# A change to a kernel

A Trainium2 kernel in raw Bass. Each change is traced through the code before it is run; then its result is given, and at the end why.

## The inputs

From the reference program:

~~~python
D_MODEL = 1024
BATCH = 1
SEQ = 512
DEPTH = 1
CTX_LEN = 256
GRID_W = 64
HEAD_DIM = 128
N_Q_HEADS = D_MODEL // HEAD_DIM
N_KV_HEADS = N_Q_HEADS // 4
GQA_GROUP = N_Q_HEADS // N_KV_HEADS
ROPE_AXIS_DIM = HEAD_DIM // 2
ROPE_THETA = 10000.0
Q_BLOCK = 128
CONV_DIM = D_MODEL
CONV_WIDTH = 31
PEER_HEADS = 8
PEER_N_KEYS = 128
PEER_EXPERTS = PEER_N_KEYS * PEER_N_KEYS
PEER_TOPK = 16
PEER_KEY_DIM = 256
PEER_HALF = PEER_KEY_DIM // 2
PEER_CHUNK = 128
N_MOD = 6
EPS = 1e-6
Q_W = N_Q_HEADS * HEAD_DIM
KV_W = N_KV_HEADS * HEAD_DIM
IN_SPLITS = (Q_W, Q_W + KV_W, Q_W + 2 * KV_W, Q_W + 2 * KV_W + 2 * CONV_DIM, Q_W + 2 * KV_W + 2 * CONV_DIM + D_MODEL)
IN_W = IN_SPLITS[-1] + D_MODEL
DEPTH_2 = 2
CHUNK = 64
CONV_CH = 512
CONV_WIDTH_2 = 3
GLA_HEADS = 4
GLA_DK = 64
GLA_DV = 128
GLA_KW = GLA_HEADS * GLA_DK
GLA_VW = GLA_HEADS * GLA_DV
GATE_RANK = 16
GATE_NORMALIZER = 16.0
GATE_LOG_MIN = -1.0
MIX_WIDTH = CONV_CH + GLA_VW
D_FF = 2816
N_EXPERTS = 8
TOP_K = 2
def setup_inputs(seed=0):
    out = dict(first_inputs(seed))
    for name, value in second_inputs(seed + 1).items():
        if name != "x":
            out[name + "_2"] = value
    return out
def setup_inputs(seed=0):
    import zlib
    import numpy as np
    out = dict(_drawn_inputs(seed))
    spreads = {}
    factors = {'ctx': 3.351,
     'b_mod': 2.731,
     'q_norm_g': 8.0,
     'k_norm_g': 8.0,
     'conv_b': 7.305,
     'conv_ln_b': 8.0,
     'gk_b_2': 8.0,
     'gla_norm_w_2': 8.0}
    for name, (base, spread) in spreads.items():
        noise = np.random.default_rng([zlib.crc32(name.encode()), seed]).standard_normal(out[name].shape)
        drawn = base * np.exp(spread * noise) if base else spread * noise
        out[name] = __import__('jax').numpy.asarray(drawn.astype(out[name].dtype))
    for name, factor in factors.items():
        out[name] = (out[name] * factor).astype(out[name].dtype)
    return out
~~~

## The kernel

This version passes the check below. Parts that the changes do not touch are left out, as marked.

~~~python
from contextlib import ExitStack, contextmanager
import numpy as np
import concourse.bass as bass
from concourse import mybir
F32 = mybir.dt.float32
U32 = mybir.dt.uint32
I32 = mybir.dt.int32
F32R = mybir.dt.float32r
ACT = mybir.ActivationFunctionType
ALU = mybir.AluOpType
AX = mybir.AxisListType
ds = bass.ds
P = 128
D = 1024
KT = D // P
T = 512
TT = T // P
# ... lines 18 to 25 left out
PH, PTOP, PKEYS = 8, 16, 128
NCAND = PTOP * PTOP
PSEL = PH * PTOP
GH, GDK, GDV, GCH = 4, 64, 128, 64
# ... lines 30 to 38 left out
ROW_SLOTS = 4
# ... lines 40 to 42 left out
SINGLES = BLOCKS - 2 * DOUBLES
FC = 2 * P
# ... lines 45 to 51 stand in the diff
W_IN_BETWEEN = (3, 2, 3, 2, 3, 2, 3, 6)
W_IN_PARTS = [(c, part, sum(W_IN_BETWEEN[:c]) + part - 2) for c in range(8) for part in range(2 + W_IN_BETWEEN[c])]
W_IN_ORDER = [8, 9, 10, 11] + [W_IN_OTHERS[other] if part > 1 else 20 + c - 8 * part for c, part, other in W_IN_PARTS]
W_IN2_ORDER = [t for c in range(4) for t in (4 + c, 8 + c)] + list(range(4)) + list(range(12, 24))
# ... lines 56 to 59 left out
MOE_SLOTS = STEPS
# ... lines 61 to 64 left out
    at = 0
# ... lines 66 to 77 left out
    at = 0
# ... lines 79 to 86 left out
        self.sem, self.base = sem, 0
    def at(self, n):
        return self.base + n
    def close(self, n):
        self.base += n
# ... lines 92 to 98 left out
class Program:
# ... lines 100 to 104 left out
        self.used = 0
    def sb(self, name, shape, dt=F32, scope=None):
        return (scope or self.ctx).enter_context(self.nc.sbuf_tensor(name, shape, dt))
    def ps(self, name, shape, dt=F32):
        return self.ctx.enter_context(self.nc.psum_tensor(name, shape, dt))
# ... lines 110 to 114 left out
        at, _ = VECTORS[name]
        return self.vectors[:, ds(at + i, n)]
    def const(self, name, rows=P, a=0, b=None):
        at, w = CONSTS[name]
        return self.consts[0:rows, at + a:at + (w if b is None else b)]
    def issue(self, sp, upto):
        upto = min(upto, sum(ap.shape[0] for ap in self.stream))
        while self.issued < upto:
# ... lines 123 to 128 left out
            first, index = self.issued, self.issued - at
            width = ap.shape[2]
            def group(turn):
                for j in range(SLOTS):
                    free = first + SLOTS * turn + j - SLOTS + 1
                    if not (isinstance(free, int) and free <= 0):
                        sp.wait_ge(self.slab_used, free)
                    sp.dma_start(self.ring[j][:, 0:width], ap[ds(index + SLOTS * turn + j, 1)].rearrange("a p n -> (a p) n")
                                 ).then_inc(self.landed[j], 16)
# ... lines 138 to 234 left out
        nc, squares = self.nc, self.squares
# ... lines 236 to 239 left out
        root, inv = self.stat[:, 0, 0:width], self.stat[:, 1, 0:width]
# ... lines 241 to 333 left out
    def spin(self, pe, n, at=None):
# ... lines 335 to 347 left out
        at = slice(k * P, (k + 1) * P)
# ... lines 349 to 368 left out
        landed, dotted = self.sig(f"row_slab_landed{j}"), self.sig("row_dotted")
# ... lines 370 to 373 left out
        landed, dotted = self.sig(f"row_slab_landed{n % ROW_SLOTS}"), self.sig("row_dotted")
        dve.wait_ge(landed.sem, landed.at(16 * (n // ROW_SLOTS + 1)))
        at = s.mring[n % ROW_SLOTS]
# ... lines 377 to 388 left out
        at = layer * NMOD
# ... lines 390 to 410 left out
        place = lambda i: s.gates[:, 2 * i:2 * i + 2, :].rearrange("p a n -> p (a n)")
# ... lines 412 to 445 left out
            def slab(i):
                pe.wait_ge(self.landed[i % SLOTS], 16 * (i // SLOTS + 1))
                for k in range(KT):
                    mm = pe.matmul(mods[:, 2 * i:2 * i + 2], self.wslab(i % SLOTS, k), s.conds[:, 2 * k:2 * k + 2], start=k == 0, stop=k == KT - 1)
                mm.then_inc(self.slab_used, 1)
# ... lines 451 to 465 left out
            def inverse(n):
                src, squares, width = sources[n]
                dve.wait_ge(rooted.sem, rooted.at(n + 1))
                dve.reciprocal(inverses[n], roots[n]).then_inc(inverted.sem, 1)
# ... lines 470 to 500 left out
        def close():
            for signal, n in ((squared, 2 * KT), (summed, 2), (rooted, 2), (inverted, 2), (scaled, 2 * KT), (normed, KT), (context, KT),
                              (cooked, 2), (ready, 1), (conded, 16), (awake, 3)):
                signal.close(n)
            for signal in rows:
                signal.close(16)
# ... lines 507 to 509 left out
        free, tapped, kept = self.sig("gate_slot_free"), self.sig("tapped"), self.sig("conv_kept")
# ... lines 511 to 571 left out
                def keep(c):
                    act.wait_ge(tapped.sem, tapped.at(TAPS * (c + 1)))
                    act.activation(s.conv[:, c, :], self.side[:, c % 2, :], ACT.Copy).then_inc(kept.sem, 1)
# ... lines 575 to 635 left out
        root, inv, mean = self.stat[:, 0, :], self.stat[:, 1, :], self.side[:, 2, :]
# ... lines 637 to 691 left out
        for signal in (centred, squared, scaled, normed):
# ... lines 693 to 700 left out
    def attend(self, s):
# ... lines 702 to 704 left out
        lined, spread, normed, ranked = sig("diagonal"), sig("side_ready"), sig("h_normed"), sig("cond_ready")
        scored, topped, biased = sig("scored"), sig("topped"), sig("biased")
        powered, inverse, probable = sig("powered"), sig("inverse"), sig("probable")
        flipped, moved_a, moved_b = sig("flipped"), sig("moved_a"), sig("moved_b")
        weighted, kept = sig("weighted"), sig("kept")
        scale = float(P) ** -0.5
        TILES = HEADS * TT
        KEYS = KV_HEADS * TT + KV_HEADS * CTX // P
        flat = lambda tile: tile.rearrange("p a n -> p (a n)")
        sums = self.side[:, 0, 0:KEYS + TILES]
# ... lines 715 to 754 left out
                def weigh(head):
                    g = head // GROUP
                    pe.wait_ge(moved_a.sem, moved_a.at(TT * (head + 1)))
                    pe.wait_ge(moved_b.sem, moved_b.at(TT * (head + 1)))
                    if head:
                        pe.wait_ge(kept.sem, kept.at(head))
                    for st in range(ST):
                        mm = pe.matmul(self.side[:, 2, :], s.v[:, st, g * P:(g + 1) * P], s.pt[:, head % 2, st, :], start=st == 0, stop=st == ST - 1)
                    mm.then_inc(weighted.sem, 1)
# ... lines 764 to 810 left out
                def exponentials(n):
                    act.wait_ge(biased.sem, biased.at(n + 1))
                    if n >= 2:
                        act.wait_ge(flipped.sem, flipped.at(n - 1))
                    act.activation(s.p[:, n % 2, :], scores(n), ACT.Exp, bias=s.bias[:, n:n + 1], scale=s.scale[:, n:n + 1],
                                   accum_out=s.total[:, n:n + 1]).then_inc(powered.sem, 1)
# ... lines 817 to 822 left out
                def keep(head):
                    act.wait_ge(weighted.sem, weighted.at(head + 1))
                    act.activation(s.o[:, head, :], self.side[:, 2, :], ACT.Copy).then_inc(kept.sem, 1)
# ... lines 826 to 908 left out
        for signal in (scored, topped, biased, powered, inverse, probable, flipped, moved_a, moved_b):
# ... lines 910 to 924 left out
    def mix_out(self, s):
# ... lines 926 to 929 left out
        with self.nc.Block() as block:
# ... lines 931 to 952 left out
            def _(act):
                def square(k):
                    act.wait_ge(self.taken, base + KT + k + 1)
                    act.activation(self.squares[:, k, :], self.x[:, k, :], ACT.Square).then_inc(squared.sem, 1)
                for n in range(NMOD):
                    self.fetch_row(act, s, self.d["ada"], columns, n)
                    k, rest = divmod(n - each * (KT + 1) - ROW_SLOTS + 1, each)
# ... lines 960 to 990 left out
    def flip_tiles(self, src, dst, to_natural, after=None, ahead=False):
        flipped, copied = self.sig("tiles_flipped"), self.sig("tiles_copied")
# ... lines 993 to 996 left out
        with self.nc.Block() as block:
# ... lines 998 to 1014 left out
            def _(dve):
                for i in range(n):
                    t, k0 = where(i)
                    dve.wait_ge(flipped.sem, flipped.at(i + 1))
# ... lines 1019 to 1029 left out
    def pick(self, dve, s, g, part):
        chain, soft = self.sig("pick_chain"), self.sig("soft_chain")
# ... lines 1032 to 1046 left out
        if part == 0:
            if tile == 0:
                at_first = self.sig("h_rounded")
                ready, count = (at_first, 2 * head + 2) if head < 2 else (staged, 2 * head + 2)
                dve.wait_ge(ready.sem, ready.at(count))
# ... lines 1052 to 1074 left out
        elif part == 5:
            found(13)
            dve.max_index(s.place[:, 0:8], s.best[:, 0:8], cand).then_inc(chain.sem, 1)
            dve.match_replace(s.spare[:], s.best[:, 0:8], cand, LOW).then_inc(chain.sem, 1)
        elif part == 6:
# ... lines 1080 to 1082 left out
            dve.max_index(s.place[:, 8:16], s.best[:, 8:16], s.spare[:]).then_inc(chain.sem, 1)
        else:
            done(17)
            dve.tensor_tensor(s.power[:, g % 4, :], s.best[:], s.best[:, 0:1].to_broadcast([P, PTOP]), ALU.subtract).then_inc(soft.sem, 1)
            dve.tensor_scalar(s.which[:, 0, :], s.place[:], 4, None, ALU.logical_shift_right).then_inc(chain.sem, 1)
            dve.tensor_scalar(s.which[:, 1, :], s.place[:], PTOP - 1, None, ALU.bitwise_and).then_inc(chain.sem, 1)
# ... lines 1089 to 1096 left out
            dve.scalar_tensor_tensor(s.expert[:, g, :], s.key[:, 0, :], float(PKEYS), s.key[:, 1, :], ALU.mult, ALU.add).then_inc(chain.sem, 1)
    def experts(self, s, gain, shift, out_gain, final, next_gain, next_shift):
        sig, d = self.sig, self.d
        row_used, coefficient = sig("row_used"), sig("coefficient")
        pe_used, lined, gelued = sig("pe_row_used"), sig("diagonal"), sig("gelued")
        soft, powered, weighted = sig("soft_chain"), sig("w_powered"), sig("h_inverted")
        keyed, scored, staged = sig("keys_loaded"), sig("key_scored"), sig("key_staged")
        rooted, inverted, scaled, normed = sig("rooted"), sig("inverted"), sig("scaled"), sig("normed")
        flipped, y_copied, y_flipped, y_added = sig("tiles_flipped"), sig("row_added"), sig("x_flipped"), sig("merged")
        y_squared, y_summed, y_rooted, y_scaled = sig("h_squared"), sig("h_summed"), sig("h_rooted"), sig("h_normed")
        summed, chain, post = sig("summed"), sig("pick_chain"), sig("residual_chain")
        landed = [sig(f"row_landed{j}") for j in range(ROWS)]
        base, n = self.used, 2 * PH
        HEADS_ALL = TT * PH
        LEAD = 2
        UPFRONT = 8
        ON_ACT = 5
# ... lines 1114 to 1126 stand in the diff
            return (2 * (g + 3), 2 * (g + 3) + 1) if 1 <= g <= (n - UPFRONT) // 2 else None
        first_made, first_kept, first_scored, first_staged = sig("slab_split"), sig("slab_rounded"), sig("h_split"), sig("h_rounded")
        FIRST = 4
# ... lines 1130 to 1143 stand in the diff
                sp.dma_start(s.keys, d["keys"]).then_inc(keyed.sem, 16)
# ... lines 1145 to 1169 stand in the diff
                dve.wait_ge(rooted.sem, rooted.at(1))
                dve.reciprocal(inv[:, 0:P], root[:, 0:P]).then_inc(inverted.sem, 1)
# ... lines 1172 to 1174 left out
                dve.reciprocal(inv[:, P:T], root[:, P:T]).then_inc(inverted.sem, 1)
                dve.wait_ge(inverted.sem, inverted.at(2))
# ... lines 1177 to 1190 stand in the diff
                    for k in range(KT):
# ... lines 1192 to 1210 stand in the diff
                    dve.reciprocal(s.inv[:], s.root[:]).then_inc(post.sem, 1)
                    dve.wait_ge(post.sem, post.at(2 * t + 2))
# ... lines 1213 to 1220 left out
                def norm(t):
                    dve.wait_ge(y_rooted.sem, y_rooted.at(t + 1))
                    dve.reciprocal(s.inv[:], s.root[:]).then_inc(post.sem, 1)
# ... lines 1224 to 1229 left out
                    dve.tensor_tensor(at, at, final.unsqueeze(2).to_broadcast([P, KT, P]), ALU.mult).then_inc(y_scaled.sem, 1)
# ... lines 1231 to 1250 stand in the diff
                            elif i == 7:
# ... lines 1252 to 1258 stand in the diff
            @block.scalar
            def _(act):
# ... lines 1261 to 1266 left out
                for i in range(FIRST):
                    act.wait_ge(first_scored.sem, first_scored.at(i // 2 + 1))
                    act.activation(s.sk[:, i, 0:P], self.bank[:, 2 + i % 2, 0:P], ACT.Copy).then_inc(first_staged.sem, 1)
# ... lines 1270 to 1272 left out
                def keep(i):
                    if i >= 2:
                        act.wait_ge(scored.sem, scored.at(i - 1))
                    act.wait_ge(self.slab_used, base + i + 1)
                    act.activation(s.pq[:, i % 2, new(i)], self.bank[:, i % 2, new(i)], ACT.Copy).then_inc(self.taken, 1)
                def stage(i):
                    act.wait_ge(scored.sem, scored.at(i + 1))
                    act.activation(s.sk[:, i, new(i)], self.bank[:, 2 + i % 2, new(i)], ACT.Copy).then_inc(staged.sem, 1)
                def exponentials(g):
                    act.wait_ge(soft.sem, soft.at(g + 1))
# ... lines 1283 to 1289 stand in the diff
                def copy(t):
                    act.wait_ge(pe_used.sem, pe_used.at(PTOP * PH * (t + 1)))
                    act.activation(s.y, sums, ACT.Copy).then_inc(y_copied.sem, 1)
                def square(t):
                    act.wait_ge(y_added.sem, y_added.at(KT * (t + 1)))
                    act.activation(s.sq, columns(self.x, t), ACT.Square).then_inc(y_squared.sem, 1)
                def root(t):
                    act.wait_ge(y_summed.sem, y_summed.at(t + 1))
                    act.activation(s.root[:], total, ACT.Sqrt, bias=self.eps[EPS], scale=1.0 / D).then_inc(y_rooted.sem, 1)
                def next_block(t):
                    act.wait_ge(y_scaled.sem, y_scaled.at(t + 1))
# ... lines 1301 to 1336 stand in the diff
                act.wait_ge(post.sem, post.at(2 * TT + 1))
# ... lines 1338 to 1340 left out
            def _(pe):
                def slab(i):
                    pos = base + i
                    pe.wait_ge(self.landed[i % SLOTS], 16 * (pos // SLOTS + 1))
                    pe.wait_ge(self.taken, max(base, pos - 1))
                    for k in range(KT):
                        if i == 0:
                            pe.wait_ge(normed.sem, normed.at(KT + k + 1))
                        mm = pe.matmul(self.bank[:, i % 2, new(i)], self.wslab(i % SLOTS, k), self.h[:, k, new(i)], start=k == 0, stop=k == KT - 1)
                    mm.then_inc(self.slab_used, 1)
                def first_tile(pair):
                    for k in range(KT):
                        if pair == 0:
                            pe.wait_ge(normed.sem, normed.at(k + 1))
                        for i in (2 * pair, 2 * pair + 1):
                            if k == 0:
                                pe.wait_ge(self.landed[i], 16 * ((base + i) // SLOTS + 1))
                            mm = pe.matmul(first_bank(i), self.wslab(i, k), self.h[:, k, 0:P], start=k == 0, stop=k == KT - 1)
                    mm.then_inc(first_made.sem, 1)
                def first_keys(pair):
                    pe.wait_ge(first_kept.sem, first_kept.at(2 * pair + 2))
                    if pair:
                        pe.wait_ge(first_staged.sem, first_staged.at(2 * pair))
# ... lines 1364 to 1366 left out
                def against_keys(i):
                    pe.wait_ge(self.taken, base + i + 1)
                    if i >= 2:
                        pe.wait_ge(staged.sem, staged.at(i - 1))
                    else:
                        pe.wait_ge(first_staged.sem, first_staged.at(FIRST))
                    for t in range(1 if i < FIRST else 0, TT):
                        mm = pe.matmul(self.bank[:, 2 + i % 2, t * P:(t + 1) * P], s.pq[:, i % 2, t * P:(t + 1) * P], s.keys[:, i, :], start=True, stop=True)
                    mm.then_inc(scored.sem, 1)
                def flip(t):
                    for k in range(KT):
# ... lines 1378 to 1393 stand in the diff
                        pe.wait_ge(y_rooted.sem, y_rooted.at(t))
# ... lines 1395 to 1407 left out
                first_keys(0)
# ... lines 1409 to 1430 stand in the diff
                        flip(1)
                    elif g == PH + 4:
                        flip(2)
                    elif g == 2 * PH + 4:
                        pe.wait_ge(row_used.sem, row_used.at(2 * PH * PTOP))
                        flip(3)
                flip_y(TT - 1)
# ... lines 1438 to 1448 stand in the diff
        scored.close(n)
# ... lines 1450 to 1459 left out
        for signal in (flipped, y_copied, y_flipped, y_squared, y_summed, y_rooted, y_scaled):
# ... lines 1461 to 1464 left out
    def mix_in(self, s, layer, gain=None, bias=None, gains=None, biases=None, scale=None, shift=None):
        base = self.used
        sig = self.sig
        chain, low, gate, split = sig("mix_chain"), sig("low"), sig("decay"), sig("slab_split")
        N, QK, V = 24, 16, 20
        with self.nc.Block() as block:
# ... lines 1471 to 1506 left out
            def _(act):
                def flat(tile, i):
                    act.activation(tile, self.bank[:, i % SLOTS, :], ACT.Copy).then_inc(self.taken, 1 if i < QK - 1 else 1 + V - QK)
# ... lines 1510 to 1596 left out
    def attend_linearly(self, s, layer, gain):
        base = self.used
        sig = self.sig
        flipped, masked, scored, weighed, parted = sig("kout_flipped"), sig("k_masked"), sig("gla_scored"), sig("gla_weighed"), sig("kout_parted")
        added, chain = sig("kv_made"), sig("state_chain")
        made, squared, summed, rooted = sig("o_made"), sig("o_squared"), sig("o_summed"), sig("o_rooted")
        oc, lined, spread = sig("o_chain"), sig("diagonal"), sig("side_ready")
        rounded, split, slab_split = sig("h_rounded"), sig("h_split"), sig("slab_split")
        moved, x_summed, averaged = sig("residual_chain"), sig("x_summed"), sig("averaged")
        half = self.const("half")
        qin = s.qk[:, 0:2, :]
        PAIRS = GH // 2
        EACH = NCH // 2 + NCH - 2
        sums = self.bank[:, 2, 0:GH * TT]
        inverse = lambda h: self.side[:, h, :]
# ... lines 1612 to 1677 left out
                def line(h):
                    for t in range(TT):
                        n = h * TT + t
                        mm = act.activation(s.diag[:, h, t * P:(t + 1) * P], self.const("ident"), ACT.Copy, scale=s.inv[:, n:n + 1])
                    mm.then_inc(lined.sem, 1)
# ... lines 1683 to 1728 left out
                                          self.const("pair").unsqueeze(1).to_broadcast([P, 2, 2 * P]), ALU.mult).then_inc(chain.sem, 1)
# ... lines 1730 to 1763 left out
        for signal in (masked, scored, weighed, parted, made, squared, lined, spread):
# ... lines 1765 to 1824 left out
        for signal in (made, halved, done):
# ... lines 1826 to 1833 left out
        chain, rounded, split = self.sig("residual_chain"), self.sig("slab_rounded"), self.sig("slab_split")
# ... lines 1835 to 1925 left out
        flipped, copied, stored = sig("tiles_flipped"), sig("tiles_copied"), sig("tokens_stored")
        routed, member, ranked, chain = sig("routed"), sig("member"), sig("ranked"), sig("route_chain")
# ... lines 1928 to 1931 left out
        at = 2 * KT * 16
        FLIPS = TT * KT // 4
        total, mean = self.side[:, 0, :], self.side[:, 1, :]
        root, inv = self.stat[:, 0, :], self.stat[:, 1, :]
# ... lines 1936 to 1991 left out
                def copy(f):
                    half, t = divmod(f % FLIPS, TT)
                    act.wait_ge(flipped.sem, flipped.at(f + 1))
                    act.activation((s.hn if f < FLIPS else s.xn)[:, t, half * T:(half + 1) * T], self.side[:, f % 4, :], ACT.Copy,
                                   scale=1.0 if f < FLIPS else ALPHA).then_inc(copied.sem, 1)
# ... lines 1997 to 2147 left out
        used, gathered, numbered = sig("moe_used"), sig("slots_gathered"), sig("slots_numbered")
        flipped, x_rounded, ready = sig("x_flipped"), sig("x_rounded"), sig("x_ready")
# ... lines 2150 to 2154 left out
        landed = [sig(f"expert_slab_landed{j}") for j in range(MOE_SLOTS)]
# ... lines 2156 to 2207 left out
                def gather(n, place):
                    pool.wait_ge(flipped.sem, flipped.at(2 * n + 2))
                    pool.nop(nofuse=True)
                    pool.tensor_copy(s.number[:], s.slot_token[:, ds(place, 1)]).then_inc(numbered.sem, 1)
                    pool.wait_ge(numbered.sem, numbered.at(n + 1))
                    pool.nop(nofuse=True)
                    pool.indirect_dma_start(out=s.xs[:], out_offset=None, in_=s.tokens,
                                                        in_offset=bass.IndirectOffsetOnAxis(ap=s.number[:], axis=0)).then_inc(gathered.sem, 16)
# ... lines 2216 to 2234 left out
                    def slab(part, c):
                        i = SLAB[part, c]
                        pe.wait_ge(split.sem, split.at(MOE_SLOTS + at_step + i + 1))
                        return s.high[:, i % ROUNDED, :], s.low[:, i % ROUNDED, :]
# ... lines 2239 to 2321 left out
                def keep(of, u):
                    block, places = of["block"], of["place"]
                    before = of["step"], of["doubles"]
                    act.wait_ge(used.sem, used.at(ROUNDED + MOE_SLABS * (of["step"] + 1)))
                    act.wait_ge(stored[u].sem, stored[u].at(16 * before[u]))
                    act.activation(s.ys[u][:, 0:T], self.side[:, 2 * u, :], ACT.Copy)
                    act.activation(s.ys[u][:, T:D], self.side[:, 2 * u + 1, :], ACT.Copy).then_inc(kept.sem, 1)
                    act.wait_ge(kept.sem, kept.at(block + u + 2))
                    act.dma_start(s.slots_y.rearrange("(b p) n -> b p n", p=P)[ds(places[u], 1)].rearrange("a p n -> (a p) n"), s.ys[u]
                                  ).then_inc(stored[u].sem, 16)
# ... lines 2332 to 2441 left out
        for signal in (turned, ht_rounded, moved):
            signal.close(STEPS * steps)
        for signal in (lit, hidden):
# ... lines 2445 to 2449 left out
        for signal in landed:
            signal.close(16 * PER * steps)
    def finish(self, s):
        sig = self.sig
        rows = [sig(f"row_landed{j}") for j in range(TOP2 * TT)]
        lined, spread, gained, factors = sig("diagonal"), sig("side_ready"), sig("gain_kept"), sig("factor_lines")
        back, loaded = sig("x_back"), sig("last_loaded")
        weighed, chain, added = sig("row_used"), sig("route_chain"), sig("merged")
        centred, squared, rooted, inverted = sig("centred"), sig("squared"), sig("rooted"), sig("inverted")
        normed, scaled, done = sig("normed"), sig("scaled"), sig("out_stored")
        flat = lambda tile: tile.rearrange("p a n -> p (a n)")
        sums = [(self.bank if t < 2 else self.side)[:, 2 * (t % 2):2 * (t % 2) + 2, :] for t in range(TT)]
        LAST = TT - 1
        with self.nc.Block() as block:
# ... lines 2464 to 2497 left out
                def square(t):
                    act.wait_ge(centred.sem, centred.at(t + 1))
                    act.activation(s.rows[:, TT + t, :], s.y[:, t, :], ACT.Square, bias=s.below[:, t:t + 1], accum_out=s.power[:, t:t + 1]).then_inc(squared.sem, 1)
                def root(first, last):
                    act.wait_ge(squared.sem, squared.at(last))
                    act.activation(s.root[:, first:last], s.power[:, first:last], ACT.Sqrt, bias=self.eps[LN_EPS], scale=1.0 / D).then_inc(rooted.sem, 1)
# ... lines 2504 to 2515 left out
            def _(dve):
# ... lines 2517 to 2528 left out
                def inverse(first, last, n):
                    dve.wait_ge(rooted.sem, rooted.at(n))
                    dve.reciprocal(s.inv[:, first:last], s.root[:, first:last]).then_inc(inverted.sem, 1)
# ... lines 2532 to 2554 left out
    def build(self):
        nc, d = self.nc, self.d
        with self.ctx:
# ... lines 2558 to 2561 left out
            self.landed = [self.ctx.enter_context(nc.semaphore(f"slab_landed{j}")) for j in range(SLOTS)]
# ... lines 2563 to 2566 left out
            self.squares = self.sb("squares", [P, KT, T])
            self.stat = self.sb("stat", [P, 2, T])
# ... lines 2569 to 2595 left out
            with ExitStack() as first:
# ... lines 2597 to 2619 left out
                with ExitStack() as inner:
                    own = self.sb("mod_rows", [P, ROW_SLOTS, D], scope=inner)
# ... lines 2622 to 2646 left out
                with ExitStack() as inner:
                    own = self.sb("mix_rows", [P, ROW_SLOTS, D], scope=inner)
# ... lines 2649 to 2652 left out
            with ExitStack() as peer:
                class s:
                    pass
                s.expert = self.sb("expert", [P, TT * PH, PTOP], U32, scope=peer)
                s.sk = self.sb("sk", [P, 2 * PH, T], scope=peer)
# ... lines 2658 to 2662 left out
                s.best = self.sb("best", [P, PTOP], scope=peer)
                s.place = self.sb("place", [P, PTOP], U32, scope=peer)
                s.which = self.sb("which", [P, 2, PTOP], U32, scope=peer)
                s.key = self.sb("key", [P, 2, PTOP], scope=peer)
                s.power = self.sb("power", [P, 4, PTOP], scope=peer)
                s.wsum = self.sb("wsum", [P, 4], scope=peer)
                s.mark = self.sb("mark", [P, 4], scope=peer)
                s.inverse = self.sb("inverse", [P, 4], scope=peer)
                s.act = self.sb("acts", [P, 2, PTOP], scope=peer)
                s.coef = self.sb("coef", [P, 2, PTOP], scope=peer)
                s.diag = self.sb("diag", [P, DIAGS, P], scope=peer)
# ... lines 2674 to 2683 stand in the diff
                s.pq = self.crow[:, 0, :].rearrange("p (a n) -> p a n", a=2)
# ... lines 2685 to 2689 left out
            for layer in range(2):
# ... lines 2691 to 2736 left out
                if layer == 0:
                    with ExitStack() as scope:
# ... lines 2739 to 2743 left out
                        with ExitStack() as inner:
                            own = self.sb("ffn_ab", [P, 2, T], scope=inner)
# ... lines 2746 to 2761 left out
            with ExitStack() as scope:
# ... lines 2763 to 2811 left out
                with ExitStack() as inner:
                    flat = lambda tile: tile.rearrange("p a n -> p (a n)")
                    own = self.sb("exp_wring", [P, MOE_SLOTS - 8, KT * FC], F32, scope=inner)
# ... lines 2815 to 2844 left out
        sem = self.ctx.enter_context(nc.semaphore("dumped"))
# ... lines 2846 to 2868 left out
def _consts():
    out = np.zeros((P, NCONST), np.float32)
    def put(name, value):
        at, w = CONSTS[name]
# ... lines 2873 to 2888 left out
    row, col = (t // 64).astype(np.float32), (t % 64).astype(np.float32)
# ... lines 2890 to 2896 left out
def _inputs(a):
# ... lines 2898 to 2924 left out
    moe = np.stack([parts[part][c] for part, c in MOE_ORDER], 1)
    return {
        "x": _channels(x), "ctx": _channels(ctx), "consts": _consts(),
        "cond": np.broadcast_to(np.stack([a["c"][0], a["c_ctx"], a["c_2"][0]]), (P, 3, D)),
        "vectors": packed, "small": np.concatenate([low, router, gk], 1),
        "last": np.broadcast_to(np.stack([a["ln2_g_2"][1], a["ln2_b_2"][1]]), (P, 2, D)),
        "w_mod": _rows(a["w_mod"][0]), "w_mod_in": _slabs(a["w_mod"][0][:, KT * P:2 * KT * P]), "ada": np.concatenate([_rows(a["ada_w_2"][0]), _rows(a["ada_w_2"][1])]),
# ... lines 2932 to 2934 left out
        "w_out2_0": _slabs(a["w_out_2"][0]), "w_out2_1": _slabs(a["w_out_2"][1]),
# ... lines 2936 to 2942 stand in the diff
    import concourse.bacc as bacc
    from concourse.bass_utils import run_bass_kernel_spmd as run
    arrays = {f"in_{k}": np.ascontiguousarray(v) for k, v in _inputs({k: np.asarray(v) for k, v in inputs.items()}).items()}
    nc = bacc.Bacc("TRN2", target_bir_lowering=False, num_devices=1)
    d = {k[3:]: nc.dram_tensor(k, v.shape, F32, kind="ExternalInput").ap() for k, v in arrays.items()}
    if stop is None:
# ... lines 2949 to 2952 left out
~~~

## The check

Each version is built for the chip and then run in the instruction-level simulator with its race detector on. The run must end, and the outputs must be finite and agree with the reference within bounds. A version can fail by a data race, a semaphore race, a deadlock, NaN or inf, wrong values, a read of memory that it has not written, or a refusal by the build. The simulator fills memory that was never written with NaN and refuses most reads of bytes that still belong to an earlier tile.

## Change 1, to the kernel above

~~~diff
--- before.py
+++ after.py
@@ -45,7 +45,7 @@
 STEPS = FF // FC
 HALF_FT = FT // 2
 LOW = -3.0e38
-ROWS = 20
+ROWS = 9
 DIAGS = 8
 PICK = 23
 W_IN_OTHERS = list(range(8)) + list(range(28, 44))
@@ -1114,13 +1114,9 @@
         flat = lambda tile: tile.rearrange("p a n -> p (a n)")
         sums, y_turned, total = flat(self.side[:, 0:2, :]), self.side[:, 2:4, :], self.side[:, 2, 0:P]
         tokens = [flat(at) for at in (self.side[:, 2:4, :], self.bank[:, 2:4, :], self.bank[:, 0:2, :], self.bank[:, 2:4, :])]
-        def u_row(g, j):
-            return j if g == 0 else PTOP + 2 * PTOP * (g - 1) + 4 * (j // 2) + j % 2
-        def v_row(g, j):
-            return PTOP + 2 * PTOP * g + (4 * (j // 2) + 2 + j % 2 if g < HEADS_ALL - 1 else j)
-        consumer = {u_row(g, j): (row_used, PTOP * g + j + 1) for g in range(HEADS_ALL) for j in range(PTOP)}
-        consumer.update({v_row(g, j): (pe_used, PTOP * g + j + 1) for g in range(HEADS_ALL) for j in range(PTOP)})
-        assert sorted(consumer) == list(range(2 * PTOP * HEADS_ALL))
+        PAIRS = PTOP // 2
+        def row_of(g, j):
+            return PTOP * g + j
         def columns(tile, t):
             return tile[:, :, t * P:(t + 1) * P]
         def late_slabs(g):
@@ -1130,14 +1126,10 @@
         first_bank = lambda i: (self.bank if i < 2 else self.side)[:, i % 2, 0:P]
         first_pq = lambda i: s.pq[:, i % 2, (i // 2) * P:(i // 2 + 1) * P]
         new = lambda i: slice(P if i < FIRST else 0, T)
-        LAST, ON_PE = HEADS_ALL - 1, (1, 4, 7, 10, 13, 15)
-        ON_DVE = [j for j in range(PTOP) if j not in ON_PE]
-        LINES = PTOP * LAST + len(ON_PE)
-        on_pe = lambda g: ON_PE if g == LAST else range(PTOP)
-        number = lambda g, j: PTOP * g + (ON_PE.index(j) if g == LAST else j)
-        rest = flat(s.sk[:, 0:2, :])
+        LAST = HEADS_ALL - 1
+        LINES = PTOP * HEADS_ALL
         def ended(g):
-            return g // PH - 1 if g % PH == 1 and g > PH else None
+            return g // PH - 1 if g % PH == 0 and 0 < g < HEADS_ALL else None
         with self.nc.Block() as block:
             @block.sync
             def _(sp):
@@ -1145,25 +1137,14 @@
                 self.issue(sp, base + n + SLOTS)
             @block.gpsimd
             def _(pool):
-                def gather(table, g, j, row):
-                    pool.indirect_dma_start(out=s.row[row % ROWS], out_offset=None, in_=table,
-                                            in_offset=bass.IndirectOffsetOnAxis(ap=s.expert[:, g, j:j + 1], axis=0)).then_inc(landed[row % ROWS].sem, 16)
-                def free(row):
-                    if row >= ROWS:
-                        used, count = consumer[row - ROWS]
-                        pool.wait_ge(used.sem, used.at(count))
-                for g in range(HEADS_ALL + 1):
-                    if g < HEADS_ALL:
-                        pool.wait_ge(chain.sem, chain.at(PICK * (g + 1)))
-                    for i in range(PTOP // 2):
-                        if g < HEADS_ALL:
-                            free(u_row(g, 2 * i + 1))
-                            for j in (2 * i, 2 * i + 1):
-                                gather(d["peer_u"], g, j, u_row(g, j))
-                        if g:
-                            free(v_row(g - 1, 2 * i + 1))
-                            for j in (2 * i, 2 * i + 1):
-                                gather(d["peer_v"], g - 1, j, v_row(g - 1, j))
+                for g in range(HEADS_ALL):
+                    pool.wait_ge(chain.sem, chain.at(PICK * (g + 1)))
+                    for j in range(PTOP):
+                        row = row_of(g, j)
+                        if row >= ROWS:
+                            pool.wait_ge(pe_used.sem, pe_used.at(row - ROWS + 1))
+                        pool.indirect_dma_start(out=s.row[row % ROWS], out_offset=None, in_=d["peer_rows"],
+                                                in_offset=bass.IndirectOffsetOnAxis(ap=s.expert[:, g, j:j + 1], axis=0)).then_inc(landed[row % ROWS].sem, 16)
             @block.vector
             def _(dve):
                 root, inv = self.stat[:, 0, :], self.stat[:, 1, :]
@@ -1177,14 +1158,16 @@
                 for k in range(KT):
                     dve.tensor_tensor(self.h[:, k, P:T], self.x[:, k, P:T], inv[:, P:T], ALU.mult).then_inc(scaled.sem, 1)
                 def dot(g, j):
-                    row = u_row(g, j)
+                    row = row_of(g, j)
                     dve.wait_ge(landed[row % ROWS].sem, landed[row % ROWS].at(16 * (row // ROWS + 1)))
-                    at = s.row[row % ROWS]
+                    at = s.row[row % ROWS][:, 0:D]
                     dve.tensor_tensor_reduce(at, at, tokens[g // PH], 1.0, 0.0, ALU.mult, ALU.add, s.act[:, g % 2, j:j + 1]).then_inc(row_used.sem, 1)
-                def weigh(g):
-                    dve.wait_ge(gelued.sem, gelued.at(g + 1))
-                    dve.wait_ge(weighted.sem, weighted.at(g + 1))
-                    dve.scalar_tensor_tensor(s.coef[:, g % 2, :], s.act[:, g % 2, :], s.inverse[:, g % 4:g % 4 + 1], s.power[:, g % 4, :],
+                def weigh(g, i):
+                    pair = slice(2 * i, 2 * i + 2)
+                    dve.wait_ge(gelued.sem, gelued.at(PAIRS * g + i + 1))
+                    if i == 0:
+                        dve.wait_ge(weighted.sem, weighted.at(g + 1))
+                    dve.scalar_tensor_tensor(s.coef[:, g % 2, pair], s.act[:, g % 2, pair], s.inverse[:, g % 4:g % 4 + 1], s.power[:, g % 4, pair],
                                              ALU.mult, ALU.mult).then_inc(coefficient.sem, 1)
                 def add(t):
                     dve.wait_ge(y_flipped.sem, y_flipped.at(t + 1))
@@ -1192,19 +1175,6 @@
                         at = self.x[:, k, t * P:(t + 1) * P]
                         dve.scalar_tensor_tensor(at, y_turned[:, k // 4, k % 4 * P:(k % 4 + 1) * P], out_gain(k), at, ALU.mult, ALU.add
                                                  ).then_inc(y_added.sem, 1)
-                def rest_of_rows():
-                    dve.wait_ge(coefficient.sem, coefficient.at(HEADS_ALL))
-                    for m, j in enumerate(ON_DVE):
-                        row, factor = v_row(LAST, j), s.coef[:, LAST % 2, j:j + 1]
-                        dve.wait_ge(landed[row % ROWS].sem, landed[row % ROWS].at(16 * (row // ROWS + 1)))
-                        if m == 0:
-                            dve.tensor_scalar(rest, s.row[row % ROWS], factor, None, ALU.mult).then_inc(row_used.sem, 1)
-                        else:
-                            dve.wait_ge(row_used.sem, row_used.at(PTOP * HEADS_ALL + m))
-                            dve.scalar_tensor_tensor(rest, s.row[row % ROWS], factor, rest, ALU.mult, ALU.add).then_inc(row_used.sem, 1)
-                    dve.wait_ge(row_used.sem, row_used.at(PTOP * HEADS_ALL + len(ON_DVE)))
-                    dve.wait_ge(pe_used.sem, pe_used.at(LINES))
-                    dve.tensor_tensor(s.y, sums, rest, ALU.add).then_inc(y_copied.sem, 1)
                 def last_block():
                     t = TT - 1
                     dve.wait_ge(y_rooted.sem, y_rooted.at(t + 1))
@@ -1231,20 +1201,25 @@
                 for g in range(LEAD):
                     for part in range(PTOP // 2):
                         self.pick(dve, s, g, part)
-                for g in range(HEADS_ALL + 1):
-                    for i in range(PTOP // 2):
-                        if g + LEAD < HEADS_ALL:
+                def inverse(g):
+                    dve.wait_ge(powered.sem, powered.at(g + 1))
+                    dve.reciprocal(s.inverse[:, g % 4:g % 4 + 1], s.wsum[:, g % 4:g % 4 + 1]).then_inc(weighted.sem, 1)
+                for g in range(HEADS_ALL):
+                    if g % PH == 0:
+                        dve.wait_ge(flipped.sem, flipped.at(g // PH + 1))
+                    inverse(g)
+                    for i in range(PAIRS):
+                        dot(g, 2 * i)
+                        if i:
+                            weigh(g, i - 1)
+                        elif g:
+                            weigh(g - 1, PAIRS - 1)
+                        dot(g, 2 * i + 1)
+                        if g == 1:
+                            self.pick(dve, s, LEAD + i // 4, 2 * (i % 4))
+                            self.pick(dve, s, LEAD + i // 4, 2 * (i % 4) + 1)
+                        elif 1 < g < HEADS_ALL - LEAD:
                             self.pick(dve, s, g + LEAD, i)
-                        if g < HEADS_ALL:
-                            if i == 0 and g % PH == 0:
-                                dve.wait_ge(flipped.sem, flipped.at(g // PH + 1))
-                            if i == 2:
-                                dve.wait_ge(powered.sem, powered.at(g + 1))
-                                dve.reciprocal(s.inverse[:, g % 4:g % 4 + 1], s.wsum[:, g % 4:g % 4 + 1]).then_inc(weighted.sem, 1)
-                            dot(g, 2 * i)
-                            dot(g, 2 * i + 1)
-                        if i == 0 and g:
-                            weigh(g - 1)
                         if ended(g) is not None:
                             if i == 3:
                                 add(ended(g))
@@ -1252,7 +1227,7 @@
                                 norm(ended(g))
                         elif ended(g - 1) is not None and i == 1:
                             scale(ended(g - 1))
-                rest_of_rows()
+                weigh(LAST, PAIRS - 1)
                 dve.tensor_tensor(s.both[:], final, self.cooked[:, 3, :], ALU.mult).then_inc(post.sem, 1)
                 add(TT - 1)
                 last_block()
@@ -1283,7 +1258,7 @@
                     act.activation(s.power[:, g % 4, :], s.power[:, g % 4, :], ACT.Exp, accum_out=s.wsum[:, g % 4:g % 4 + 1]).then_inc(powered.sem, 1)
                     act.activation(s.mark[:, g % 4:g % 4 + 1], self.eps[EPS], ACT.Gelu)
                 def line(g, j):
-                    place = number(g, j)
+                    place = row_of(g, j)
                     if place >= DIAGS:
                         act.wait_ge(pe_used.sem, pe_used.at(place - DIAGS + 1))
                     act.activation(s.diag[:, place % DIAGS, :], self.const("ident"), ACT.Copy, scale=s.coef[:, g % 2, j:j + 1]).then_inc(lined.sem, 1)
@@ -1301,36 +1276,56 @@
                     for k in range(KT):
                         at = slice(t * P, (t + 1) * P)
                         act.activation(self.h[:, k, at], self.x[:, k, at], ACT.Identity, scale=next_gain(k), bias=next_shift(k))
-                for i in range(0, UPFRONT, 2):
+                def serve(g, i):
+                    pair = slice(2 * i, 2 * i + 2)
+                    act.wait_ge(row_used.sem, row_used.at(PTOP * g + 2 * i + 2))
+                    act.activation(s.act[:, g % 2, pair], s.act[:, g % 2, pair], ACT.Gelu).then_inc(gelued.sem, 1)
+                    act.wait_ge(coefficient.sem, coefficient.at(PAIRS * g + i + 1))
+                    line(g, 2 * i)
+                    line(g, 2 * i + 1)
+                for i in range(0, 4, 2):
                     for step in (keep, stage):
                         step(i)
                         step(i + 1)
-                    if i >= 4:
-                        exponentials(i // 2 - 2)
-                for g in range(HEADS_ALL + 1):
-                    if g:
+                exponentials(0)
+                exponentials(1)
+                serve(0, 0)
+                keep(4)
+                serve(0, 1)
+                keep(5)
+                stage(4)
+                stage(5)
+                serve(0, 2)
+                keep(6)
+                serve(0, 3)
+                keep(7)
+                stage(6)
+                stage(7)
+                for i in range(4, PAIRS):
+                    serve(0, i)
+                for g in range(1, HEADS_ALL):
+                    if ended(g) is not None:
+                        copy(ended(g))
+                    for i in range(PAIRS):
+                        serve(g, i)
+                        if late_slabs(g) is not None:
+                            if i in (2, 4):
+                                keep(late_slabs(g)[(i - 2) // 2])
+                            elif i in (5, 6):
+                                stage(late_slabs(g)[i - 5])
                         if ended(g) is not None:
-                            copy(ended(g))
-                        act.wait_ge(coefficient.sem, coefficient.at(g))
-                        for j in on_pe(g - 1):
-                            line(g - 1, j)
-                            if late_slabs(g) is not None:
-                                if j in (6, 10):
-                                    keep(late_slabs(g)[(j - 6) // 4])
-                                elif j in (12, 14):
-                                    stage(late_slabs(g)[(j - 12) // 2])
-                            if ended(g) is not None:
-                                if j == 9:
-                                    square(ended(g))
-                                elif j == 13:
-                                    root(ended(g))
-                            elif ended(g - 1) is not None and j == 7:
-                                next_block(ended(g - 1))
-                    if g < HEADS_ALL:
-                        act.wait_ge(row_used.sem, row_used.at(PTOP * (g + 1)))
-                        act.activation(s.act[:, g % 2, :], s.act[:, g % 2, :], ACT.Gelu).then_inc(gelued.sem, 1)
-                    if g + LEAD < HEADS_ALL:
+                            if i == 4:
+                                square(ended(g))
+                            elif i == 6:
+                                root(ended(g))
+                        elif ended(g - 1) is not None and i == 3:
+                            next_block(ended(g - 1))
+                    if g == 1:
+                        exponentials(LEAD)
+                        exponentials(LEAD + 1)
+                    elif g + LEAD < HEADS_ALL:
                         exponentials(g + LEAD)
+                copy(TT - 1)
                 act.activation(self.one_root, self.eps[EPS], ACT.Sqrt)
                 square(TT - 1)
                 root(TT - 1)
@@ -1378,16 +1373,19 @@
                         mm = pe.transpose(tokens[t][:, k * P:(k + 1) * P], self.h[:, k, t * P:(t + 1) * P], self.const("ident"))
                     mm.then_inc(flipped.sem, 1)
                 def add_row(g, j):
-                    row, t = v_row(g, j), g // PH
+                    row, t = row_of(g, j), g // PH
                     first, last = g % PH == 0 and j == 0, g % PH == PH - 1 and j == PTOP - 1
                     if first and t:
                         pe.wait_ge(y_copied.sem, y_copied.at(t))
                     pe.wait_ge(landed[row % ROWS].sem, landed[row % ROWS].at(16 * (row // ROWS + 1)))
-                    pe.wait_ge(lined.sem, lined.at(number(g, j) + 1))
+                    pe.wait_ge(lined.sem, lined.at(row + 1))
                     for half in range(2):
-                        mm = pe.matmul(sums[:, half * T:(half + 1) * T], s.diag[:, number(g, j) % DIAGS, :], s.row[row % ROWS][:, half * T:(half + 1) * T],
+                        mm = pe.matmul(sums[:, half * T:(half + 1) * T], s.diag[:, row % DIAGS, :], s.row[row % ROWS][:, D + half * T:D + (half + 1) * T],
                                        start=first, stop=last, skip_group_check=True)
                     mm.then_inc(pe_used.sem, 1)
+                def add_pair(g, i):
+                    add_row(g, 2 * i)
+                    add_row(g, 2 * i + 1)
                 def flip_y(t):
                     pe.wait_ge(y_copied.sem, y_copied.at(t + 1))
                     if t:
@@ -1409,22 +1407,28 @@
                 first_keys(1)
                 flip(0)
                 for i in range(0, UPFRONT, 2):
+                    if i >= 4:
+                        add_pair(0, i - 4)
                     slab(i)
+                    if i >= 4:
+                        add_pair(0, i - 3)
                     slab(i + 1)
                     against_keys(i)
                     against_keys(i + 1)
-                for g in range(1, HEADS_ALL + 1):
-                    for j in on_pe(g - 1):
-                        add_row(g - 1, j)
+                for i in range(4, PAIRS):
+                    add_pair(0, i)
+                for g in range(1, HEADS_ALL):
+                    for i in range(PAIRS):
+                        add_pair(g, i)
                         if late_slabs(g) is not None:
-                            if j in (4, 8):
-                                slab(late_slabs(g)[(j - 4) // 4])
-                            elif j in (10, 12):
-                                against_keys(late_slabs(g)[(j - 10) // 2])
+                            if i in (1, 3):
+                                slab(late_slabs(g)[(i - 1) // 2])
+                            elif i in (4, 5):
+                                against_keys(late_slabs(g)[i - 4])
                         if ended(g) is not None:
-                            if j == 3:
+                            if i == 1:
                                 flip_y(ended(g))
-                            elif j == 11:
+                            elif i == 5:
                                 sum_squares(ended(g))
                     if g == PH - 2:
                         pe.wait_ge(staged.sem, staged.at(n))
@@ -1438,11 +1442,13 @@
                 self.spin(pe, 6, self.bank[:, 0, 0:2 * P])
                 sum_squares(TT - 1)
         for j, signal in enumerate(landed):
-            signal.close(16 * len([row for row in consumer if row % ROWS == j]))
-        row_used.close(PTOP * HEADS_ALL + len(ON_DVE))
+            signal.close(16 * len(range(j, LINES, ROWS)))
+        row_used.close(LINES)
         for signal in (pe_used, lined):
             signal.close(LINES)
-        for signal in (coefficient, gelued, soft, powered, weighted):
+        for signal in (coefficient, gelued):
+            signal.close(PAIRS * HEADS_ALL)
+        for signal in (soft, powered, weighted):
             signal.close(HEADS_ALL)
         chain.close(PICK * HEADS_ALL)
         keyed.close(16)
@@ -2674,10 +2680,9 @@
                 s.root = self.sb("peer_root", [P, P], scope=peer)
                 s.inv = self.sb("peer_inv", [P, P], scope=peer)
                 s.both = self.sb("peer_both", [P, KT], scope=peer)
-                own = self.sb("row", [P, ROWS - 4, D], scope=peer)
+                own = self.sb("row", [P, ROWS - 1, 2 * D], scope=peer)
                 flat = lambda tile: tile.rearrange("p a n -> p (a n)")
-                s.row = [own[:, j, :] for j in range(ROWS - 4)] + [
-                    flat(self.squares[:, 0:2, :]), flat(self.squares[:, 2:4, :]), flat(self.stat[:]), self.crow[:, 1, :]]
+                s.row = [own[:, j, :] for j in range(ROWS - 1)] + [flat(self.squares[:, 0:4, :])]
                 s.keys = flat(self.squares[:, 4:8, :]).rearrange("p (g n) -> p g n", n=PKEYS)
                 s.y = flat(self.squares[:, 4:6, :])
                 s.sq = flat(self.squares[:, 6:8, :]).rearrange("p (k n) -> p k n", n=P)
@@ -2936,7 +2941,7 @@
         "ffn_up": _slabs(np.concatenate([gate, up], 2).reshape(D, 2 * FF)),
         "ffn_down": np.ascontiguousarray(down).reshape(2 * KT, P, HALF_FT * P),
         "keys": np.ascontiguousarray(a["peer_keys"][0].reshape(2 * PH, PKEYS, P).transpose(2, 0, 1)),
-        "peer_u": a["peer_u"][0], "peer_v": a["peer_v"][0],
+        "peer_rows": np.concatenate([a["peer_u"][0], a["peer_v"][0]], 1),
         "moe": moe,
     }
 def kernel(stop=None, **inputs):
~~~

### Trace

1. The diff in order.
 - ROWS 20 -> 9.
 - `u_row`, `v_row`, `consumer` and the uniqueness assert go; `row_of(g, j) = 16g + j` and PAIRS = 8 arrive.
 - The split of the last group between PE and DVE (`ON_PE`, `ON_DVE`, `rest`) goes; LINES = 16 * 32 = 512; `ended(g)` moves to g = 8, 16, 24.
 - Pool: one gather per row from `peer_rows`, gated on `pe_used`.
 - DVE: `dot` works in columns 0:D; `weigh(g, i)` goes per pair; `rest_of_rows` is removed; new `inverse(g)` and new loop order.
 - ACT: `serve(g, i)`, a new start order, `exponentials` moved, `copy(TT - 1)` added.
 - PE: `add_row` reads columns D:2D; `add_pair` is interleaved into the upfront slabs and the loop.
 - Closing counts of landed, row_used, coefficient, gelued.
 - Allocation `[P, 8, 2*D]` plus `squares[:, 0:4]`; input `peer_rows`.

2. Space and shapes. Own rows were 16 * 1024 * 4 = 65536 bytes per partition and are now 8 * 2048 * 4 = 65536, the same. The ninth slot, `flat(self.squares[:, 0:4, :])`, is 4 * 512 = 2048 elements, matching the others; `s.keys` is in squares 4:8, so disjoint. `peer_rows` concatenates u and v along axis 1 into 2048-wide rows, and `d` is built from the `arrays` keys, so the name exists. Closes.

3. Can a gather overwrite a slot still in use? Row r waits `pe_used.at(r - 9 + 1)`: row 9 waits for 1, row 511 for 503. PE's `add_row` follows `lined.at(row + 1)`, whose line follows `coefficient`, whose weigh follows `gelued`, whose Gelu follows `row_used.at(16g + 2i + 2)`. So both the PE read and the DVE dot of the old row are finished. Landed counts are 16 * (row // 9 + 1), and slot 0 closes at 16 * len(range(0, 512, 9)) = 16 * 57. Closes.

4. PSUM at the start. `sums` is side banks 0 and 1, where `first_bank(2)` and `first_bank(3)` also lie. Does the earlier `add_pair(0, 0)` overwrite them too soon? PE passes `first_keys(1)` beforehand, which waits `first_kept.at(4)`, so all four are copied out. `flip(0)` puts tokens[0] in side banks 2 and 3, clear of sums. Closes.

5. Does the upfront interleaving hang? ACT does keep and stage 0 to 3, `exponentials(0)`, `exponentials(1)`, then `serve(0, 0)`. DVE has picked groups 0 and 1, does `inverse(0)` (powered 1), `dot(0, 0)`, `dot(0, 1)`, `dot(0, 2)`, `weigh(0, 0)`. `serve(0, 0)` wants row_used 2 and coefficient 1, both met. PE at i = 4 runs `add_pair(0, 0)`, then slab(4), which ACT's `keep(4)` wants; `serve(0, 1)` feeds `add_pair(0, 1)`, then slab(5), `keep(5)`, and `against_keys(4)` and (5). i = 6 repeats the pattern. Stages 4 to 7 are issued before `serve(0, 4)`. `weigh(0, 4)` comes after `dot(0, 10)`, whose row 10 needs pe_used 2, from pair 0. This start moves.

6. Group 1 on DVE. `inverse(1)` wants powered 2: both upfront exponentials are done. `dot(1, 0)` is row 16, wanting pe_used 8, served by pairs 0 to 3. Then `weigh(0, 7)` gives coefficient 8, which releases `serve(0, 7)`. Pick 2 needs staged 6 and pick 3 needs staged 8, and stages 4 to 7 precede ACT's group 1. For i = 1 to 7, `weigh(1, i - 1)` runs, that is weigh(1, 0) to weigh(1, 6). Coefficient at the end of DVE group 1: 7 from group 0, plus 1, plus 7, is 15.

7. Group 1 on ACT, late slabs 8 and 9. keep(8) at i = 2 follows PE's slab(8) at i = 1; keep(9) at i = 4 follows slab(9) at i = 3; stages at i = 5 and 6 follow `against_keys` at i = 4 and 5. `serve(1, 6)` wants coefficient 8 + 6 + 1 = 15, which is reached. `serve(1, 7)` does `act.wait_ge(coefficient.sem, coefficient.at(PAIRS * g + i + 1))`, which is 16. The sixteenth increment is `weigh(1, 7)`.

8. Where is `weigh(1, 7)` issued? In the DVE loop, `elif g: weigh(g - 1, PAIRS - 1)` runs at i = 0 of g = 2, after `dot(2, 0)`. Before that, g = 2 begins with `inverse(2)`, which does `dve.wait_ge(powered.sem, powered.at(g + 1))`, that is 3. Is powered 3 available by then? `exponentials(g)` increments powered once each, and two have been issued, 0 and 1. The third is `exponentials(LEAD)` under `if g == 1:`, which stands after the `for i in range(PAIRS)` loop, hence behind `serve(1, 7)` on ACT's queue.

9. The cycle in full: ACT is held in `serve(1, 7)` for coefficient 16; DVE is held in `inverse(2)` for powered 3; each is behind the other. The Trainium skill's PSUM page calls the ScalarE and VectorE queues strict FIFO, so neither later instruction can pass its blocked predecessor. Could another engine supply an increment? Among the printed lines coefficient is incremented only by `weigh` and powered only by `exponentials`; `PAIRS * HEADS_ALL` and `HEADS_ALL` are their closing totals, so no spare increments exist. Timing cannot alter it.

10. Would the middle groups have the same trouble? At g = 4, `inverse(4)` wants powered 5 from `exponentials(4)`, issued after ACT's group 2, whose last serve needs `weigh(2, 7)` at DVE g = 3. That precedes g = 4, so the cycle exists only at g = 2, where the exponential is one group late.

11. Remaining places. act and coef slots use g % 2: a coef pair is rewritten only after `gelued` of the later group, which ACT issues after its lines of group g - 2. diag slots wait pe_used eight rows back. At g = 8, `copy(0)` waits pe_used 128, so `flip_y(0)` overwrites tokens[0] only after group 7's dots. `copy(TT - 1)` waits pe_used 512, equal to LINES. Picks cover 2 and 3 at g = 1 and 4 to 31 at g = 2 to 29, all 32 groups. No second fault found here.

12. Weighing: buffer reuse, space and the start all close. The wait cycle of steps 7 to 9 is certain on every schedule and comes in the second group, before any output. The forecast is that the run stops with ACT and DVE waiting on each other.

Verdict before the run: it deadlocks (chance of passing: 3 in 100).

### Result

The version deadlocked.

~~~text
DeadlockException: Deadlock detected!
simulate(): machine quiescent with 19 timeline(s) still parked — deadlock:
  Core 0: ACT waits for DVE, DVE waits for ACT.
  The program has branches, so an instruction said to be still to come may never run.
  Core 0: ACT is stuck at I-9313 (EventSemaphore, just before kernel.py:1264): coefficient (Sem164) is 15 and must be >= 16. DVE I-6258 (TensorScalarPtr, kernel.py:1170) would add 1, but comes 3 instructions after I-6254, where DVE is stuck; 240 more instructions would add to it.
  Core 0: DVE is stuck at I-625
~~~

## Trying a fix

Steps 7 to 9 found it: `coefficient` 15 against 16 is `serve(1, 7)` awaiting `weigh(1, 7)`, behind `inverse(2)` on DVE. The message cuts off at DVE's stuck instruction. A repair must put group g - 1's last weigh before `inverse(g)`, and `inverse(g)` before `weigh(g, 0)`.

~~~diff
--- before.py
+++ after.py
@@ -1208,5 +1208,4 @@
                     if g % PH == 0:
                         dve.wait_ge(flipped.sem, flipped.at(g // PH + 1))
-                    inverse(g)
                     for i in range(PAIRS):
                         dot(g, 2 * i)
@@ -1215,4 +1214,6 @@
                         elif g:
                             weigh(g - 1, PAIRS - 1)
+                        if i == 0:
+                            inverse(g)
                         dot(g, 2 * i + 1)
                         if g == 1:
~~~

`dot(2, 0)` needs only pe_used 24, so `weigh(1, 7)` brings coefficient to 16, ACT finishes group 1 and issues `exponentials(2)`, whose pick is already done, and `inverse(2)` gets powered 3. `weigh(g, 0)` still follows `inverse(g)` and waits for `weighted`. Every count and space total stays. The risk is a second fault later, at the block ends g = 8, 16, 24 or in left-out lines, which this hang hid; the traced waits there close. Chance of passing: 82 in 100.

The patched version passed the check.

The run confirms that moving `inverse(g)` alone ends the wait cycle; nothing behind it failed in the simulator (the patched version was not run on a chip). It cures the fault, adds no wait and keeps the whole change. The sentence before the run, "A repair must put group g - 1's last weigh before `inverse(g)`", is too strong: by the code, `exponentials(LEAD)` issued ahead of `serve(1, 7)` would also break it, untested alone.

## Why change 1 failed

The rule: two in-order queues deadlock when each blocks on an increment issued behind the other's block. It comes from the issue order in the code and from the Trainium skill's PSUM page, which calls the ScalarE and VectorE queues strict FIFO.

Before the change, `weigh(g - 1)` at `i == 0` preceded the reciprocal at `i == 2`, and `exponentials(g + LEAD)` ran from g = 0. A chip would hang too: no other printed line raises either semaphore.

The trace in hindsight. Steps 7 to 9 decided it and hold. Recounted as well: row 511 waits for 503, slot 0 has 57 landings, `dot(1, 0)` needs 8, picks reach 31. Step 10's claim that the cycle exists only at g = 2 holds: `exponentials(3)` follows `serve(1, 7)`, whose `weigh(1, 7)` stands in g = 2, before `inverse(3)`. Step 4 rested partly on unprinted increments of `first_kept`. Step 11 named no second fault, and the patched version supports that for the simulator.

To carry over. When work is split into finer pairs that hand over between two in-order engines, write both queues across a group boundary and check that the last pair's increment is issued before the next group's wait on something the other engine does only after that pair.
